# A change to a kernel

A Trainium2 kernel in raw Bass. Each change is traced through the code before it is run; then its result is given, and at the end why.

## The inputs

From the reference program:

~~~python
D_MODEL = 1024
BATCH = 1
SEQ = 512
DEPTH = 1
MIX_DIM = D_MODEL
RWKV_HEADS = 8
RWKV_HEAD_DIM = 64
RWKV_DIM = RWKV_HEADS * RWKV_HEAD_DIM
LORA_W = 64
LORA_A = 64
LORA_G = 128
DIFF_HEADS = 4
DIFF_HEAD_DIM = 64
DIFF_DIM = DIFF_HEADS * 2 * DIFF_HEAD_DIM
RWKV_COLS = 3 * RWKV_DIM + LORA_W + LORA_A + LORA_G
DIFF_COLS = 3 * DIFF_DIM
IN_COLS = RWKV_COLS + DIFF_COLS
Q_BLOCK = 128
D_FF = 2816
CONV_WIDTH = 3
DECAY_SCALE = math.exp(-0.5)
RWKV_LN_EPS = 64e-5
NORM_EPS = 1e-6
SUBLN_EPS = 1e-5
NEG_INF = -1e30
D_CONV = D_MODEL // 2
D_POOL = D_MODEL // 2
D_SC = D_MODEL // 2
CONV_A_K = 31
SC_K = 3
POOL_WINDOWS = (2, 4, 8, 16)
N_POOL_GROUPS = len(POOL_WINDOWS)
POOL_GROUP_DIM = D_POOL // N_POOL_GROUPS
POOL_OUT_DIM = D_MODEL // N_POOL_GROUPS
MAX_WINDOW = max(POOL_WINDOWS)
N_BRANCH = 3
PROJ_SPLITS = (D_CONV, 2 * D_CONV, 2 * D_CONV + D_POOL, 2 * D_CONV + D_POOL + D_SC,
               2 * D_CONV + D_POOL + 2 * D_SC, 2 * D_CONV + D_POOL + 3 * D_SC)
def setup_inputs(seed=0):
    out = dict(first_inputs(seed))
    for name, value in second_inputs(seed + 1).items():
        if name != "x":
            out[name + "_2"] = value
    return out
def setup_inputs(seed=0):
    import zlib
    import numpy as np
    out = dict(_drawn_inputs(seed))
    spreads = {}
    factors = {'k_k': 6.963,
     'ln_x_b': 4.177,
     'lambda_q1': 5.401,
     'conv_b': 2.723,
     'norm_mix_g_2': 3.634,
     'conv_a_b_2': 21.926,
     'ln_a_g_2': 34.076,
     'ln_a_b_2': 30.727,
     'pool_scale_2': 7.391,
     'norm_x_g_2': 8.0,
     'norm_mem_g_2': 8.0,
     'norm_ffn_g_2': 4.288,
     'b_rg_2': 29.867,
     'b_re_2': 49.485,
     'norm_f_g_2': 7.901}
    for name, (base, spread) in spreads.items():
        noise = np.random.default_rng([zlib.crc32(name.encode()), seed]).standard_normal(out[name].shape)
        drawn = base * np.exp(spread * noise) if base else spread * noise
        out[name] = __import__('jax').numpy.asarray(drawn.astype(out[name].dtype))
    for name, factor in factors.items():
        out[name] = (out[name] * factor).astype(out[name].dtype)
    return out
~~~

## The kernel

This version passes the check below. Parts that the changes do not touch are left out, as marked.

~~~python
import math
from contextlib import ExitStack
import concourse.bass as bass
from concourse import mybir
F32 = mybir.dt.float32
F32R = mybir.dt.float32r
ALU = mybir.AluOpType
ACT = mybir.ActivationFunctionType
AX = mybir.AxisListType
P = 128
D = 1024
S = 512
KT = D // P
TT = S // P
# ... lines 15 to 19 left out
DECAY_SCALE = math.exp(-0.5)
LAM_INIT = 0.8 - 0.6 * math.exp(-0.3 * 0)
# ... lines 22 to 24 left out
RING = 4
# ... lines 26 to 38 left out
NBLK, NTILE = _b, _t
# ... lines 40 to 49 left out
PCOLS = [("ln_attn_pre", 8), ("mu", 14), ("w_decay0", 4), ("w_iclr0", 4), ("k_k", 4), ("k_a", 4), ("r_k", 4),
# ... lines 51 to 53 left out
         ("w_router", KT * 20), ("b_router", 20), ("lam", 4 * HD)]
CCOLS = [("ident", P), ("ones", P), ("blk", P), ("eps", 8), ("alibi", S), ("mask_nr", 2 * HD), ("mask_lv", LEVELS * HD),
         ("reset", S), ("spare", S), ("id64", HD), ("invcnt", 4 * POOL_PAD), ("rank", 4),
# ... lines 57 to 66 stand in the diff
        out[name] = (at, w)
        at += w
    return out, at
PO, NPAR = offsets(PCOLS)
CO, NCST = offsets(CCOLS)
def build(nc, xT, memT, wstream, params, consts, lora, poolw, normf, out):
    with ExitStack() as ctx:
# ... lines 74 to 76 left out
        KB = 1024
        def at(name, shape, offset, dt=F32):
            assert offset + 4 * math.prod(shape) <= nc.sbuf_usable_end, name
            return nc.alloc_sbuf_tensor_at(name, [P, *shape], dt, offset=offset)
        top_of = {}
        def sb(name, shape, dt=F32):
            top_of[name] = top[0]
# ... lines 84 to 88 left out
        wl = at("wl", [RING, KT, 2, P], top_of["raw"], F32R)
        cst = sb("cst", [NCST])
# ... lines 91 to 96 left out
        sml = sb("sml", [64])
        rs, sd = sml[:, 0:4], sml[:, 4:8]
        lam_d, lam_e, lam_n, g08 = sml[:, 8:10], sml[:, 10:12], sml[:, 12:13], sml[:, 13:14]
        kn = sml[:, 32:40].rearrange("p (t h) -> p t h", h=2)
        vn = sml[:, 40:48].rearrange("p (t h) -> p t h", h=2)
        hn = sml[:, 48:52]
        mx = sml[:, 16:20]
        nmx = sml[:, 20:24]
        den = sml[:, 24:28]
        rden = sml[:, 28:32]
# ... lines 107 to 111 left out
        ar = top[0]
# ... lines 113 to 119 left out
        QT = at("QT", [4, S], ar + 40 * KB)
        KD = at("KD", [4, S], xt_off)
        DV = at("DV", [TT, S], xt_off + 8 * KB)
        SC = at("SC", [2, 2, S], ar + 48 * KB)
        SQO = sq
        ring = top_of["raw"] + 16 * KB
        AT = at("AT", [TT, S], ring + 40 * KB)
        Wt = [at("Wr", [8, S], top_of["raw"]), at("Wx", [8, S], x_off)]
# ... lines 128 to 142 left out
        wo = [top_of["raw"], x_off]
        GTt = [at(f"GT{i}", [NCH, HD], wo[i] + 10 * KB) for i in range(2)]
# ... lines 145 to 150 stand in the diff
        yv = at("yv", [2, S], ar + 52 * KB)
        cpar = at("cpar", [64], ar + 56 * KB)
# ... lines 153 to 158 left out
        wrh = at("wrh", [KT, P], top_of["cst"] + 4 * CO["alibi"][0], F32R)
        wrl = at("wrl", [KT, P], top_of["cst"] + 4 * CO["alibi"][0] + 4 * KB, F32R)
# ... lines 161 to 173 left out
        NF = at("NF", [D], top_of["pw"])
# ... lines 175 to 177 left out
        G1 = at("G1", [TT, 4, P], top_of["cst"] + 4 * CO["alibi"][0], F32R)
# ... lines 179 to 200 left out
        MGa = at("MGa", [4, S], top_of["cst"] + 4 * CO["alibi"][0])
# ... lines 202 to 214 left out
        mb = ctx.enter_context(nc.psum_tensor("mb", [P, 4, S], F32))
        def cs(name, a=0, b=None):
            o, w = CO[name]
            return cst[:, o + a:o + (w if b is None else b)]
# ... lines 219 to 221 left out
        ident, ones, blk = cs("ident"), cs("ones"), cs("blk")
# ... lines 223 to 231 left out
        dchain, achain = sem("dchain"), sem("achain")
        names = ("lam_dot lora_act at_sc at_mx at_e at_p at_t at_te at_o at_sq at_ss at_sd at_done rk_up rk_upg "
# ... lines 234 to 242 left out
        def in_beats(main, side, pairs=4):
            for ct in range(pairs):
                for beat in BEATS:
                    if beat in main:
                        main[beat](ct)
                    for name in SIDE.get(beat, ()):
                        if name in side:
                            side[name](ct + 1)
                        elif name[:-1] in side and name[-1].isdigit():
                            side[name[:-1]](TT * ct + int(name[-1]))
                        elif "head_" + name in side:
                            side["head_" + name](ct)
# ... lines 255 to 274 left out
        def score_of(u, c):
            i = u % TT
            w = (i + 1) * P
            return mb[:, 2 + c, P * (i == 1):P * (i == 1) + w]
        def turned_of(u):
            i = u % TT
            return mb[:, 2, P * (i == 1):P * (i == 1) + (i + 1) * P]
        block = ctx.enter_context(nc.Block())
        @block.sync
        def _(sp):
            first = CO["alibi"][0]
            sp.dma_start(par[:, :], params).then_inc(in_par, 16)
            sp.dma_start(cst[:, 0:first], consts[:, 0:first]).then_inc(in_par, 16)
# ... lines 288 to 292 left out
            sp.dma_start(cst[:, first:], consts[:, first:]).then_inc(in_rest, 16)
# ... lines 294 to 367 left out
        def _(pe):
            mm = nc.tensor.matmul
            def mm3(out_, a, b, start, stop):
                mm(out_, a[0], b[0], start=start, stop=False)
                mm(out_, a[0], b[1], start=False, stop=False)
                return mm(out_, a[1], b[0], start=False, stop=stop)
# ... lines 374 to 402 left out
            def norm_sums(r, nt=TT):
                pe.wait_ge(sq_used, KT * (r + 1))
                for t in range(nt):
                    last = mm(mb[:, 0, t:t + 1], sqa[:, t * P:(t + 1) * P], ones[:, 0:1], start=True, stop=True)
                last.then_inc(st_sum, 1)
            def norm_spread(r, nt=TT):
                pe.wait_ge(rs_ready, NARROW[r])
                for t in range(nt):
                    last = mm(mb[:, 1, t * P:(t + 1) * P], rs[:, t:t + 1].to_broadcast([P, P]), ident,
# ... lines 412 to 416 left out
            def raw_blocks(name, r):
                for b in range(2):
                    n, t = B0[name] + b, T0[name] + 2 * b
                    begin_block(n, t)
                    for k in range(KT):
# ... lines 422 to 428 left out
                        if b == 0 and r in SUMMED:
                            pe.wait_ge(sq_ready, KT * r + k + 1)
                            mm(mb[:, 0, :], ones, sq[:, k % 2, :], start=(k == 0),
                               stop=(k == KT - 1)).then_inc(sq_used, 1)
                        elif b == 0 and k == KT - 1:
                            pe.wait_ge(sq_used, KT * (r + 1))
                            mm(mb[:, 0, :], ones, sqa[:, :], start=True, stop=True).then_inc(st_sum, 1)
            def pair_sums(dst, src):
                for t in range(TT):
                    last = mm(dst[:, 2 * t:2 * t + 2], src[:, t * P:(t + 1) * P],
                              blk.rearrange("p (h c) -> p h c", h=2)[:, :, 0], start=True, stop=True)
                return last
            def pair_spread(dst, src):
                for t in range(TT):
                    for hh in range(2):
                        last = mm(dst[HD * hh:HD * hh + HD, t * P:(t + 1) * P],
                                  src[:, t, hh:hh + 1].to_broadcast([P, HD]), ident, start=True, stop=True)
# ... lines 446 to 462 left out
            def scores(u):
                h, i = divmod(u, TT)
                if u == 0:
                    pe.wait_ge(evac, 26)
                else:
                    pe.wait_ge(s["at_te"], u - (i == 1))
                    if i == 0:
# ... lines 470 to 489 stand in the diff
                    last = mm(mb[:, 2, t:t + 1], SQO[:, 0, t * P:(t + 1) * P], ones[:, 0:1], start=True, stop=True)
                last.then_inc(s["at_ss"], 1)
            def head_spread(h):
                pe.wait_ge(s["at_rr"], h + 1)
                for t in range(TT):
                    last = mm(mb[:, 2, t * P:(t + 1) * P], hn[:, t:t + 1].to_broadcast([P, P]), ident,
                              start=True, stop=True)
                last.then_inc(s["at_sp"], 1)
            def up(ct):
# ... lines 499 to 508 left out
                mm(bank(0, 1), lor[0:64, 0, c], LO[0:64, :], start=True, stop=True)
                mm(bank(1, 1), lor[64:128, 0, c], LO[64:128, :], start=True, stop=True).then_inc(s["rk_up"], 1)
            def up_gate(ct):
                if ct < 4:
                    pe.wait_ge(s["rk_sig"], ct + 1)
                    mm(bank(0, 1), lor[:, 1, ct * P:(ct + 1) * P], GLO[:, :], start=True,
# ... lines 515 to 518 left out
            def turned_in(ct, i, a):
                if i:
                    pe.wait_ge(s["rk_toke"], 4 * ct + i)
                for t in range(TT):
                    last = nc.tensor.transpose(acc[:, 3, t * P:(t + 1) * P], a(t), ident)
                last.then_inc(s["rk_tok"], 1)
            def bonus(ct):
                pe.wait_ge(s["rk_toke"], 4 * ct + 4)
                mm(acc[:, 3, :], blk, Wt[ct % 2][:, 3, :], start=True, stop=True).then_inc(s["rk_bsum"], 1)
            def products(hh, x, left):
                ps = hp(hh)
                for t in range(TT):
                    for c in range(2):
                        o = t * P + HD * c
                        last = mm(bank(hh, x)[hp(c), t * P:(t + 1) * P].rearrange("p (a j) -> p a j", a=2),
                                  left[ps, o:o + HD], AR[ps, t, :, hp(c)], start=True, stop=True)
                return last
            def nr(ct):
# ... lines 537 to 539 left out
                for hh in range(2):
                    ps = hp(hh)
                    for t in range(TT):
                        for c in range(2):
                            o = t * P + HD * c
                            last = mm(turn_bank(hh)[hp(c), t * HD:(t + 1) * HD], AR[ps, t, 0, hp(c)],
# ... lines 546 to 555 stand in the diff
                for hh in range(2):
# ... lines 557 to 562 stand in the diff
                        last = mm(out_[hp(c), t * HD:(t + 1) * HD], left(hp(c), t), right(hp(c), t),
                                  start=True, stop=True)
                return last
            def turn_t(hh):
                by_halves(turn_bank(hh), lambda p, t: Tm[p, hh, t, :],
                          lambda p, t: ident[p, p]).then_inc(s["rk_tt"], 1)
            def level(l):
                def run(ct):
# ... lines 571 to 575 left out
                    if l == 4:
                        turn(TT * ct)
                        turn(TT * ct + 1)
# ... lines 579 to 612 left out
            def wu(ct):
                for hh in range(2):
                    pe.wait_ge(s["rk_tte"], 12 * ct + 10 + hh + 1)
                    pe.wait_ge(s["rk_xe"], 2 * ct + hh + 1)
                    for t in range(TT):
                        for c in range(2):
                            last = mm(bank(hh, 0)[hp(c), t * P:(t + 1) * P], TTm[hp(c), hh, t, :],
                                      AXb[hp(c), t, hh].rearrange("p a b -> p (a b)"), start=True, stop=True)
                    last.then_inc(s["rk_wu"], 1)
            def gh(ct):
                for hh in range(2):
                    ps = hp(hh)
                    pe.wait_ge(s["rk_wue"], 2 * ct + hh + 1)
                    for c in range(NCH):
                        t, cp = c // 2, hp(c % 2)
                        g, h = slice(t * HD, (t + 1) * HD), slice(256 + t * HD, 256 + (t + 1) * HD)
                        mm(acc[ps, c % 2, g], WU[cp, hh, t, 0:HD], Btok[cp, t, ps], start=True, stop=True)
# ... lines 630 to 635 stand in the diff
                    for t in range(TT):
                        for hh in range(2):
                            last = mm(bank(c, 1)[hp(hh), t * HD:(t + 1) * HD], WU[hp(c), hh, t, 0:HD],
                                      NR[hp(c), hh, t, 1, :], start=True, stop=True)
                    last.then_inc(s["rk_z"], 1)
            def y1(ct):
                for t in range(TT):
                    for c in range(2):
                        for hh in range(2):
                            o = acc[hp(hh), c, t * HD:(t + 1) * HD]
                            mm(o, WU[hp(c), hh, t, HD:P], NR[hp(c), hh, t, 1, :], start=True, stop=False)
                            last = mm(o, Vtok[hp(c), t, hp(hh)], AKRK[hp(c), hh, t, 1, :], start=False,
                                      stop=True)
                last.then_inc(s["rk_y1"], 1)
            def enter(c):
                def run(ct):
# ... lines 652 to 654 left out
                    for hh in range(2):
                        ps = slice(HD * hh, HD * hh + HD)
                        last = mm(mb[ps, 0, 0:HD], GTt[ct % 2][ps, c - 1, :], STt[ct % 2][ps, c - 1, :],
# ... lines 658 to 668 left out
            def y(ct):
# ... lines 670 to 673 left out
                for c in range(1, NCH):
                    for hh in range(2):
                        last = mm(acc[hp(hh), y_bank(ct), c * HD:(c + 1) * HD], STt[ct % 2][hp(hh), c, :],
# ... lines 677 to 681 left out
            def mu(ct):
                pe.wait_ge(s["rk_ys"], ct + 1)
                mm(mean_bank(ct), blk, Wt[ct % 2][:, 0, :], start=True, stop=True).then_inc(s["rk_mu"], 1)
# ... lines 685 to 691 left out
            up(0)
            up_gate(0)
            def last_mu(ct):
                if ct == 3:
                    mu(ct)
                    head_spread(ct)
            def last_var(ct):
                if ct == 3:
# ... lines 700 to 706 stand in the diff
            for b in range(1, 4):
                n, t = B0["out"] + b, T0["out"] + 2 * b
# ... lines 709 to 716 left out
            def group(name, i, hidden, need=None, spread=None, first=0):
# ... lines 718 to 722 left out
                for b in range(first, hidden):
                    if spread is not None and b % 2 == 0:
                        spread(i, b // 2)
                    block_tiles(n_of(b), t0 + 2 * b, (B0[name] + b) % RING, (T0[name] + 2 * b) % 4,
                                need=need if b == first else None)
# ... lines 728 to 732 left out
            group("ffn", 0, 8, need=(xn_ready, 9), first=2)
# ... lines 734 to 738 left out
            def pooled(m):
# ... lines 740 to 743 left out
                mm(mb[:, 2 + m % 2, :], pw[:, m // 2, (m % 2) * P:(m % 2 + 1) * P], PL[:, m // 2, :],
# ... lines 745 to 761 left out
            for b in range(4):
                n, t = B0["gate"] + 10 + b, T0["gate"] + 24 + 2 * b
                block_tiles(n, t, n % RING, t % 4)
                if b == 0:
                    pe.wait_ge(s["la_in"], 1)
                    mm(mb[:, 0, :], ones, sqa[:, :], start=True, stop=True).then_inc(s["la_mu"], 1)
                elif b == 1:
                    pe.wait_ge(s["la_sum"], 4)
                    for x in range(TT):
                        last = mm(mb[:, 1, x:x + 1], sqa[:, x * P:(x + 1) * P], ones[:, 0:1], start=True,
                                  stop=True)
                    last.then_inc(s["la_var"], 1)
                elif b == 2:
                    pe.wait_ge(s["la_rr"], 1)
                    for y in range(TT):
                        last = mm(mb[:, 1, y * P:(y + 1) * P], hn[:, y:y + 1].to_broadcast([P, P]), ident,
# ... lines 778 to 794 left out
            def x_scores(u):
                h, i = divmod(u, TT)
# ... lines 797 to 799 left out
                for k in range(2):
                    last = mm(x_bank(u), QX[:, 2 * h + k, i * P:(i + 1) * P], KX[:, 2 * h + k, :],
                              start=(k == 0), stop=(k == 1))
                last.then_inc(s["xs_sc"], 1)
            def x_turn(u):
# ... lines 805 to 807 left out
                for j in range(2):
                    last = nc.tensor.transpose(mb[:, 2 + u % 2, j * P:(j + 1) * P], PX[:, u % 2, j * P:(j + 1) * P],
                                               ident)
                last.then_inc(s["xs_t"], 1)
            def x_out(h):
# ... lines 813 to 815 left out
                for v in range(2):
                    for j in range(2):
                        last = mm(acc[:, v, :], VX[:, j, h * 256 + v * P:h * 256 + (v + 1) * P], PTx[:, j, :],
# ... lines 819 to 841 left out
            for t in range(TT):
                last = nc.tensor.transpose(acc[:, t, 0:P], LGT[:, t * P:(t + 1) * P], ident)
            last.then_inc(s["rt_lg"], 1)
            def spread_gate(i, e):
# ... lines 846 to 849 left out
                for t in range(TT):
                    last = mm(mb[:, 2 + e % 2, t * P:(t + 1) * P], gcur[:, t, e:e + 1].to_broadcast([P, P]), ident,
# ... lines 852 to 881 left out
            def gathered(i, first=False, last_group=False):
# ... lines 883 to 885 left out
                def turn_hidden(b):
# ... lines 887 to 891 left out
                    nc.tensor.transpose(mb[:, 2 + b % 2, 0:P], tmp[:, b % 2, P:2 * P], ident).then_inc(s["f_ht"], 1)
# ... lines 893 to 938 left out
            for q in range(8):
# ... lines 940 to 943 left out
                for k in range(4):
                    last = nc.tensor.transpose(mb[:, 2 + q % 2, k * P:(k + 1) * P],
                                               XTG[:, 4 * half + k, t * P:(t + 1) * P], ident)
                last.then_inc(s["f_tok"], 1)
            pe.wait_ge(s["f_mask"], 1)
            for t in range(TT + 1):
                for j in range(min(t + 1, TT)):
                    last = mm(mb[:, 0, t * 16:(t + 1) * 16], (uptor if j == t else onesr)[:, :],
# ... lines 952 to 970 left out
            with pe.Else():
                gathered(0, first=True)
# ... lines 973 to 976 left out
        def _(act):
            actv = nc.scalar.activation
            chain_n = [0]
            def link(ins):
                chain_n[0] += 1
                ins.then_inc(achain, 1)
                act.wait_ge(achain, chain_n[0])
# ... lines 984 to 1022 left out
            def square(q, src):
# ... lines 1024 to 1026 left out
            def norm_root(r, nt=TT, preload=True):
                if preload:
                    actv(sml[:, 60:61], cs("eps", 0, 1), ACT.Sqrt)
                if r in WIDE:
# ... lines 1031 to 1034 left out
                    actv(sqa[:, :], mb[:, 0, :], ACT.Sqrt, bias=cs("eps", 0, 1), scale=1.0 / D).then_inc(sd_ready, 1)
                    return
                else:
                    act.wait_ge(st_sum, OTHERS[r])
                    sums = mb[:, 0, 0:nt]
                actv(sd[:, 0:nt], sums, ACT.Sqrt, bias=cs("eps", 0, 1), scale=1.0 / D).then_inc(sd_ready, 1)
# ... lines 1041 to 1047 left out
            for k in range(KT):
# ... lines 1049 to 1051 left out
                square(k, XT[:, k, :])
# ... lines 1053 to 1060 left out
            for b in range(13):
                if 0 < b < 10:
                    ahead(B0["in"] + b)
                if b == 10:
# ... lines 1065 to 1068 left out
                    actv(lam_e, lam_d, ACT.Exp).then_inc(s["lora_act"], 1)
                    act.wait_ge(s["rk_kk"], 1)
                    actv(Wt[0][:, 5, :], Wt[0][:, 4, :], ACT.Square).then_inc(s["rk_ksq"], 1)
                elif b == 11:
                    act.wait_ge(s["rk_kss"], 1)
                    actv(kn, mb[:, 1, 8:16].rearrange("p (t h) -> p t h", h=2), ACT.Sqrt).then_inc(s["rk_ksd"], 1)
                    actv(sml[:, 60:61], cs("eps", 0, 1), ACT.Exp)
                for t in (2 * b, 2 * b + 1):
# ... lines 1077 to 1079 left out
                    elif t < 18:
                        direct(t, QT[:, t - 14, :], acc[:, t % 4, :], 0.125)
                    elif t < 22:
                        direct(t, KD[:, t - 18, :], acc[:, t % 4, :])
                    else:
                        c, j = divmod(t - 22, 2)
                        direct(t, DV[:, 2 * j:2 * j + 2, c * 256:(c + 1) * 256],
# ... lines 1087 to 1096 stand in the diff
                h, i = divmod(u, TT)
                act.wait_ge(s["at_t"], u + 1 + (i == 0))
                if i == 0 and h:
                    act.wait_ge(s["at_o"], h)
                actv(AT[:, 0:i + 1, i * P:(i + 1) * P], turned_of(u).rearrange("p (a b) -> p a b", b=P),
                     ACT.Copy).then_inc(s["at_te"], 1)
            def head_square(h):
                act.wait_ge(s["at_o"], h + 1)
                actv(SQO[:, 0, :], mb[:, 3, :], ACT.Square).then_inc(s["at_sq"], 1)
            def head_root(h):
                act.wait_ge(s["at_ss"], h + 1)
                actv(hn, mb[:, 2, 0:TT], ACT.Sqrt, bias=cs("eps", 1, 2), scale=1.0 / P).then_inc(s["at_sd"], 1)
            def gbuf(ct):
                return ev[:, ct % 2, 2:S + 2]
            def up(ct):
                if ct < 4:
                    W = Wt[ct % 2]
                    act.wait_ge(s["rk_up"], ct + 1)
                    actv(W[:, 0, :], bank(0, 1), ACT.Tanh, bias=pr("w_decay0", ct), scale=0.5)
                    actv(W[:, 1, :], bank(1, 1), ACT.Tanh, bias=pr("w_iclr0", ct), scale=0.5).then_inc(s["rk_sig"], 1)
            def up_gate(ct):
# ... lines 1118 to 1126 left out
            def exps(ct):
                if ct < 4:
                    W = Wt[ct % 2]
                    act.wait_ge(s["rk_cum"], 2 * ct + 1)
                    actv(W[:, 6, :], W[:, 2, :], ACT.Exp).then_inc(s["rk_exp"], 1)
# ... lines 1132 to 1138 stand in the diff
                if ct < 4:
                    act.wait_ge(s["rk_kss"], ct + 1)
                    actv(kn, mb[:, 1, 8:16].rearrange("p (t h) -> p t h", h=2), ACT.Sqrt).then_inc(s["rk_ksd"], 1)
# ... lines 1142 to 1151 left out
            def turned_t(l):
                def run(ct):
# ... lines 1154 to 1165 left out
                    elif l < LEVELS - 1:
                        if l == 2:
                            actv(sml[:, 60:61], cs("eps", 0, 1), ACT.Exp)
                        if l < 4:
                            exp(TT * ct + l - 2)
                        else:
                            turned(TT * ct)
                            turned(TT * ct + 1)
# ... lines 1174 to 1176 left out
                    elif l == LEVELS - 1:
                        ax(ct)
                        turned_t(LEVELS)(ct)
                        exp(TT * ct + 2)
                return run
            def wu(ct):
# ... lines 1183 to 1189 left out
            def mu(ct):
# ... lines 1191 to 1193 left out
            def var(ct):
                act.wait_ge(s["rk_var"], ct + 1)
                actv(vn, var_bank(ct)[:, 0:2 * TT].rearrange("p (t h) -> p t h", h=2), ACT.Sqrt, bias=cs("eps", 2, 3),
                     scale=1.0 / HD).then_inc(s["rk_sd"], 1)
            def affine(ct):
                W = Wt[ct % 2]
# ... lines 1200 to 1209 stand in the diff
            def last_var(ct):
                if ct == 3:
                    var(ct)
# ... lines 1213 to 1222 stand in the diff
                    act.wait_ge(sq_used, q - 1)
                actv(sq[:, q % 2, :], acc[:, t % 4, :], ACT.Square).then_inc(sq_ready, 1)
# ... lines 1225 to 1233 left out
            for m in range(KT):
                act.wait_ge(x_ready, m + 1)
                raw_upper(2, m, "ln_ffn_pre")
                square(16 + m, XT[:, m, :])
# ... lines 1238 to 1243 left out
            def group(name, i, hidden):
# ... lines 1245 to 1248 left out
                for b in range(hidden + 4):
# ... lines 1250 to 1261 left out
                    if b >= hidden and k == 2 and name == "ffn":
                        for m in (2 * (b - hidden), 2 * (b - hidden) + 1):
                            act.wait_ge(s["acc_added"], m + 1)
                            square(24 + m, Fo[:, m, :])
# ... lines 1266 to 1269 left out
            for m in range(KT):
                act.wait_ge(x_ready, 8 + m + 1)
                raw_upper(4, m, "norm_mix")
                square(32 + m, XT[:, m, :])
# ... lines 1274 to 1300 left out
            for b in range(4):
# ... lines 1302 to 1312 left out
                elif b == 1:
                    actv(sml[:, 60:61], cs("eps", 0, 1), ACT.Sqrt)
                    act.wait_ge(s["la_var"], 1)
                    actv(hn, mb[:, 1, 0:TT], ACT.Sqrt, bias=cs("eps", 0, 1),
                         scale=2.0 / D).then_inc(s["la_sd"], 1)
                elif b == 2:
                    for c in range(4):
                        act.wait_ge(s["la_y"], c + 1)
                        actv(CA[:, c, :], CA[:, c, :], ACT.Silu, bias=pr("ln_a_b", c),
# ... lines 1322 to 1328 left out
            for k in range(KT):
                square(40 + k, MT[:, k, :])
# ... lines 1331 to 1336 left out
            for m in range(KT):
                act.wait_ge(x_ready, 16 + m + 1)
                square(48 + m, XT[:, m, :])
# ... lines 1340 to 1357 left out
            def x_exp(u):
                act.wait_ge(s["xs_mx"], u + 1)
                actv(EXx[:, u % 2, :], x_bank(u), ACT.Exp, bias=nmx[:, u % 4:u % 4 + 1],
                     accum_out=den[:, u % 4:u % 4 + 1]).then_inc(s["xs_e"], 1)
            def x_parts(b):
                for m in (2 * b, 2 * b + 1):
                    act.wait_ge(x_ready, 24 + m + 1)
                    actv(XRH[:, m, :], XT[:, m, :], ACT.Copy).then_inc(s["rx_hi"], 1)
                    square(56 + m, XT[:, m, :])
# ... lines 1367 to 1369 left out
            def x_turned(u):
                h, i = divmod(u, TT)
# ... lines 1372 to 1453 left out
            for x in range(2):
                a, e = ((1, 2), (11, 12))[x]
                act.wait_ge(s["rt_sub"], 1 + x)
                actv(rt[:, e, :], rt[:, a, :], ACT.Exp).then_inc(s["rt_exp"], 1)
# ... lines 1458 to 1468 left out
            def row_sums(first, per):
                for t in range(TT):
                    act.wait_ge(s["xf_ready"], first + per * (t + 1))
                    link(actv(sq[:, :, :].rearrange("p a b -> p (a b)"), XTK[:, t, :], ACT.Square,
                              accum_out=fss[:, t:t + 1]))
                    link(actv(fsd[:, t:t + 1], fss[:, t:t + 1], ACT.Sqrt, bias=cs("eps", 0, 1), scale=1.0 / D))
                    act.nop().then_inc(s["fs_ready"], 1)
            chained = chain_n[0]
            with act.If(crowded > 0):
# ... lines 1478 to 1482 left out
                actv(sml[:, 63:64], cs("eps", 0, 1), ACT.Sqrt)
# ... lines 1484 to 1490 left out
            with act.Else():
                act.nop().then_inc(s["f_ye"], 1)
                actv(sml[:, 62:63], cs("eps", 0, 1), ACT.Silu)
                gathered(0, first=True)
# ... lines 1495 to 1499 left out
        def _(dve):
            v = nc.vector
            state = {"sem": dchain, "base": 0, "n": 0}
            def link(ins):
                state["n"] += 1
                ins.then_inc(state["sem"], 1)
                dve.wait_ge(state["sem"], state["base"] + state["n"])
# ... lines 1507 to 1604 left out
            for t, dst in enumerate(dsts):
# ... lines 1606 to 1610 left out
                v.scalar_tensor_tensor(out=dst, in0=tmp[:, t % 2, :], scalar=pr("mu", t), in1=e[:, 2:S + 2],
# ... lines 1612 to 1619 left out
            v.tensor_reduce(lam_d, tmp[:, 0, 0:128].rearrange("p (a b) -> p a b", a=2), AX.X,
# ... lines 1621 to 1624 left out
            link(v.tensor_scalar(lam_n, lam_n, -LAM_INIT, None, ALU.add))
            link(v.tensor_scalar(g08, pr("subln", 0), 1.0 - LAM_INIT, None, ALU.mult))
            link(v.tensor_scalar(pr("k_a", 0, 4), pr("k_a", 0, 4), 0.5, None, ALU.mult))
# ... lines 1628 to 1662 stand in the diff
                dve.wait_ge(s["at_sd"], h + 1)
                v.reciprocal(hn, hn).then_inc(s["at_rr"], 1)
            def decay(ct):
                if ct < 4:
# ... lines 1667 to 1669 left out
                    v.tensor_tensor_scan(W[:, 2, :], cs("reset"), W[:, 0, :], 0.0, ALU.mult, ALU.add).then_inc(s["rk_cum"], 1)
# ... lines 1671 to 1687 left out
            def scaled(ct):
# ... lines 1689 to 1702 left out
            def hats(ct):
# ... lines 1704 to 1710 left out
            def hat_r(ct):
# ... lines 1712 to 1717 left out
            def hat(ct):
                if ct == 4:
                    dve.wait_ge(s["at_t"], 16)
# ... lines 1721 to 1728 left out
            def more_in(ct):
# ... lines 1730 to 1733 left out
            def last_in(ct):
# ... lines 1735 to 1737 left out
            def ends(ct):
# ... lines 1739 to 1744 left out
            def bonus(ct):
                dve.wait_ge(s["rk_bsum"], ct + 1)
                v.tensor_tensor(BON[:, :], acc[:, 3, :], V[:, ct, :], ALU.mult).then_inc(s["rk_bonus"], 1)
                link(v.tensor_tensor(GTt[ct % 2][:, :, :], cs("id64").unsqueeze(1).to_broadcast([P, NCH, HD]), pc_of(ct),
                                     ALU.mult))
            def masked(dst, hh, x):
                mask = cs("mask_nr").unsqueeze(1).to_broadcast([P, TT, P])
# ... lines 1752 to 1755 left out
            def lv(l):
                return cs("mask_lv", l * HD, (l + 1) * HD).unsqueeze(1).to_broadcast([P, TT, HD])
            def nr(ct):
                key_hat(ct)
                keys(ct + 1)
                for hh in range(2):
# ... lines 1762 to 1765 left out
                    v.tensor_tensor(Tm[:, hh], Qm[:, hh], cs("id64").unsqueeze(1).to_broadcast([P, TT, HD]),
                                    ALU.add).then_inc(s["rk_tm"], 1)
            def ak(ct):
                if ct:
                    mu(ct - 1)
# ... lines 1771 to 1776 stand in the diff
                        dve.wait_ge(s["rk_q"], 12 * ct + 2 * l + hh + 1)
                        v.tensor_tensor(Qm[:, hh], by_tok(bank(hh, 0)[:, 0:TT * HD]), lv(l),
                                        ALU.mult).then_inc(s["rk_qm"], 1)
                    if ct and l == 2:
                        var(ct - 1)
# ... lines 1782 to 1789 stand in the diff
                        att_weights(TT * ct)
                    if l == 4:
# ... lines 1792 to 1798 left out
                    if l == 1:
                        if ct:
# ... lines 1801 to 1807 stand in the diff
                dve.wait_ge(s["rk_hs"], ct + 1)
                g2 = GT[:, :, :].rearrange("p (t a) j -> p a t j", a=2)
# ... lines 1810 to 1832 left out
            def mu(ct):
# ... lines 1834 to 1840 left out
            def normed(ct, step):
                W = Wt[ct % 2]
                if step == 0:
                    dve.wait_ge(s["rk_vs"], 2 * ct + 1)
                    v.tensor_tensor(W[:, 1, :], W[:, 1, :], mb[:, 1, :], ALU.mult).then_inc(s["rk_vs"], 1)
# ... lines 1846 to 1851 stand in the diff
                    head_norm(ct)
# ... lines 1853 to 1858 stand in the diff
            keys_by_norm(0)
            decay(0)
            scaled(0)
            hats(0)
            hat_r(0)
# ... lines 1864 to 1871 stand in the diff
            v.tensor_tensor(R[:, 3, :], Wt[1][:, 1, :], ev[:, 1, 2:S + 2], ALU.mult).then_inc(s["rk_done"], 1)
            dve.wait_ge(s["rk_done"], 4)
# ... lines 1874 to 2291 left out
            def weighted(h, t):
                weights = 12 if h else -(-(NBLK - t) // RING)
                dve.wait_ge((loaded_2nd if h else loaded)[t], 16 * weights + 16)
# ... lines 2295 to 2361 left out
def pack(inputs):
# ... lines 2363 to 2410 left out
    mu = cols(g["mu_shift"][0])
# ... lines 2412 to 2442 left out
def constants():
# ... lines 2444 to 2450 left out
    eps = np.broadcast_to(np.array([[1e-6, 1e-5, 64e-5] + [0.0] * 5]), (P, 8))
# ... lines 2452 to 2473 left out
~~~

## The check

Each version is built for the chip and then run in the instruction-level simulator with its race detector on. The run must end, and the outputs must be finite and agree with the reference within bounds. A version can fail by a data race, a semaphore race, a deadlock, NaN or inf, wrong values, a read of memory that it has not written, or a refusal by the build. The simulator fills memory that was never written with NaN and refuses most reads of bytes that still belong to an earlier tile.

## Change 1, to the kernel above

~~~diff
--- before.py
+++ after.py
@@ -57,10 +57,10 @@
          ("upto", P), ("count", P), ("token", 2 * TT), ("base", 16)]
 BEATS = ["nr", "ak", "l1", "l2", "l3", "l4", "l5", "x", "wu", "gh", "s2", "s3", "y1", "s4", "s5", "s6", "s7",
          "y", "mu", "var"]
-SIDE = {"l1": ["scores0", "scores1"], "l2": ["max1"], "l3": ["weights1"], "l4": ["scores2"], "x": ["weights2"],
-        "wu": ["turn2", "turned2"], "s2": ["up", "max3"], "s3": ["decay", "up_gate", "exp3", "exps"],
-        "s4": ["weights3", "scaled"], "s5": ["turn3", "turned3", "hats", "hat_r"], "s6": ["out", "square", "hat"],
-        "s7": ["sums", "more"], "y": ["root"], "mu": ["ends"]}
+SIDE = {"l1": ["scores0", "scores1"], "l3": ["weights1"], "l4": ["scores2"], "x": ["weights2"],
+        "wu": ["turned2"], "s2": ["up", "max3"], "s3": ["decay", "up_gate", "exps", "exp3", "root_table"],
+        "s4": ["scaled", "hats"], "s5": ["hat_r", "weights3", "turn3", "turned3"], "s6": ["out", "square", "hat"],
+        "s7": ["out_2nd", "sums", "more"], "y": ["root"], "mu": ["ends"]}
 def offsets(cols):
     at, out = 0, {}
     for name, w in cols:
@@ -145,6 +145,9 @@
         STt = [at(f"ST{i}", [NCH, HD], wo[i] + 8 * KB) for i in range(2)]
         HSt = [at(f"HS{i}", [NCH, HD], wo[i] + 14 * KB) for i in range(2)]
         Fo = at("Fo", [KT, S], ar + 32 * KB)
+        far = at("far", [S], top_of["cst"] + 4 * CO["alibi"][0], F32R)
+        slopes = at("slopes", [P], ar + 56 * KB, F32R)
+        inv = at("inv", [2, 2, P], ar + 56 * KB + 512)
         HH = at("HH", [KT, S], ar, F32R)
         HL = at("HL", [KT, S], ar + 16 * KB, F32R)
         gl = at("gl", [2, S], ar + 48 * KB)
@@ -470,20 +473,32 @@
                         pe.wait_ge(s["at_done"], h)
                 w = (i + 1) * P
                 for c in range(2):
-                    last = mm(score_of(u, c), QT[64 * c:64 * c + 64, h, i * P:(i + 1) * P],
-                              KD[64 * c:64 * c + 64, h, 0:w], start=True, stop=True)
+                    mm(score_of(u, c), QT[64 * c:64 * c + 64, h, i * P:(i + 1) * P],
+                       KD[64 * c:64 * c + 64, h, 0:w], start=True, stop=False)
+                    last = mm(score_of(u, c), slopes[:, :], far[:, S - w:S], start=False, stop=True)
                 last.then_inc(s["at_sc"], 1)
             def turn(u):
                 pe.wait_ge(s["at_p"], u + 1 + (u % TT == 0))
                 for j in range(u % TT + 1):
-                    last = nc.tensor.transpose(turned_of(u)[:, j * P:(j + 1) * P], SC[:, u % 2, 0, j * P:(j + 1) * P], ident)
+                    for c in range(2):
+                        last = mm(turned_of(u)[:, j * P:(j + 1) * P], SC[:, u % 2, c, j * P:(j + 1) * P],
+                                  inv[:, u % 2, c, :], start=(c == 0), stop=(c == 1))
                 last.then_inc(s["at_t"], 1)
-            def head_out(h):
+            def out_part(h, js):
                 pe.wait_ge(s["at_te"], TT * (h + 1))
-                for j in range(TT):
+                for j in js:
                     last = mm(mb[:, 3, j * P:S], DV[:, j, h * P:(h + 1) * P], AT[:, j, j * P:S],
                               start=(j == 0), stop=(j == TT - 1))
-                last.then_inc(s["at_o"], 1)
+                    if j == TT - 1:
+                        last.then_inc(s["at_o"], 1)
+            def head_out(h):
+                out_part(h, (0,) if h < 3 else range(TT))
+            def head_out_2nd(h):
+                if h < 3:
+                    out_part(h, (1,))
+            def last_sums(h):
+                if h == 3:
+                    head_sums(h)
             def head_sums(h):
                 pe.wait_ge(s["at_sq"], h + 1)
                 for t in range(TT):
@@ -546,10 +561,11 @@
                                       BT[ps, o:o + HD], start=True, stop=True)
                     last.then_inc(s["rk_q"], 1)
                 if ct:
-                    head_spread(ct - 1)
+                    out_part(ct - 1, (2, 3))
             def ak(ct):
                 if ct:
                     mu(ct - 1)
+                    head_sums(ct - 1)
                 else:
                     pe.wait_ge(s["rk_g"], 1)
                 pe.wait_ge(s["rk_hat"], 3 * ct + 2)
@@ -557,6 +573,8 @@
                     if hh and ct:
                         pe.wait_ge(s["rk_d"], ct)
                     products(hh, 1, KH).then_inc(s["rk_ak"], 1)
+                if ct:
+                    head_spread(ct - 1)
             def by_halves(out_, left, right):
                 for t in range(TT):
                     for c in range(2):
@@ -630,6 +648,8 @@
                         mm(acc[ps, c % 2, h], Btok[cp, t, ps], WU[cp, hh, t, HD:P], start=True, stop=False)
                         last = mm(acc[ps, c % 2, h], Ktok[cp, t, ps], Vtok[cp, t, ps], start=False, stop=True)
                     last.then_inc(s["rk_gh"], 1)
+                    if hh == 0:
+                        turn(TT * ct + 2)
                 scores(TT * ct + 3)
                 pe.wait_ge(s["rk_bonus"], ct + 1)
                 for c in range(2):
@@ -700,7 +720,7 @@
                     var(ct)
             main = {"nr": nr, "ak": ak, "wu": wu, "gh": gh, "y1": y1, "y": y, "mu": last_mu, "var": last_var}
             main |= {f"l{l}": level(l) for l in range(1, LEVELS)} | {f"s{c}": enter(c) for c in range(2, NCH)}
-            in_beats(main, {"scores": scores, "turn": turn, "head_out": head_out, "head_sums": head_sums,
+            in_beats(main, {"scores": scores, "turn": turn, "head_out": head_out, "head_out_2nd": head_out_2nd, "head_sums": last_sums,
                             "up": up, "up_gate": up_gate})
             var_spread(3)
             out_first(MIXED[3:])
@@ -1087,10 +1107,12 @@
                                acc[:, t % 4, :].rearrange("p (a b) -> p a b", a=2))
             def exp(u):
                 w = (u % TT + 1) * P
-                act.wait_ge(s["at_mx"], u + 1)
+                act.wait_ge(s["at_mx"], u + 1 + (u % TT == 0))
+                if u >= 2:
+                    act.wait_ge(s["at_t"], u - 1)
                 for c in range(2):
                     x = 2 * (u % 2) + c
-                    last = actv(SC[:, u % 2, c, 0:w], SC[:, u % 2, c, 0:w], ACT.Exp, bias=nmx[:, x:x + 1],
+                    last = actv(SC[:, u % 2, c, 0:w], score_of(u, c), ACT.Exp, bias=nmx[:, x:x + 1],
                                 accum_out=den[:, x:x + 1])
                 last.then_inc(s["at_e"], 1)
             def turned(u):
@@ -1132,7 +1154,6 @@
                     actv(W[:, 7, :], W[:, 2, :], ACT.Exp, scale=-1.0)
                     act.wait_ge(s["rk_cum"], 2 * ct + 2)
                     actv(W[:, 3, :], W[:, 3, :], ACT.Exp).then_inc(s["rk_exp"], 1)
-                    actv(sml[:, 60:61], cs("eps", 0, 1), ACT.Sqrt)
                 else:
                     split_hi(13, 16 * (13 // RING + 1), TILES_TO[13 - RING])
             def roots(ct):
@@ -1200,10 +1221,20 @@
                 act.wait_ge(s["rk_vs"], 2 * ct + 2)
                 actv(W[:, 1, :], W[:, 1, :], ACT.Identity, bias=pr("ln_x_b", ct),
                      scale=pr("ln_x_w", ct)).then_inc(s["rk_sd"], 1)
+            def root_table(ct):
+                actv(sml[:, 60:61], cs("eps", 0, 1), ACT.Sqrt)
+            def last_square(h):
+                if h == 3:
+                    head_square(h)
+            def last_root(h):
+                if h == 3:
+                    head_root(h)
             def before_mu(ct):
                 key_square(ct + 1)
                 if ct:
+                    head_square(ct - 1)
                     mu(ct - 1)
+                    head_root(ct - 1)
             def last_mu(ct):
                 if ct == 3:
                     mu(ct)
@@ -1213,10 +1244,11 @@
             up(0)
             up_gate(0)
             exps(0)
+            root_table(0)
             main = {"ak": before_mu, "wu": wu, "gh": gh, "mu": last_mu, "var": last_var}
             main |= {f"l{l}": turned_t(l) for l in range(1, LEVELS)}
-            in_beats(main, {"exp": exp, "turned": turned, "head_square": head_square, "head_root": head_root,
-                            "up": up, "up_gate": up_gate, "exps": exps})
+            in_beats(main, {"exp": exp, "turned": turned, "head_square": last_square, "head_root": last_root, "up": up,
+                            "up_gate": up_gate, "exps": exps, "root_table": root_table})
             def taken_out(t, dst, q):
                 act.wait_ge(acc_ready, t + 1)
                 if q >= 2:
@@ -1628,35 +1660,29 @@
             v.tensor_scalar(pr("w_decay0", 0, 8), pr("w_decay0", 0, 8), 0.5, None, ALU.mult).then_inc(s["lora_act"], 1)
             v.tensor_scalar(GLO[:, :], GLO[:, :], 0.5, 0.5, ALU.mult, ALU.add).then_inc(s["lora_act"], 1)
             lowered[0] = B0["out"] + 3
-            def att_scaled(u):
-                h, i = divmod(u, TT)
-                w = (i + 1) * P
-                slope = 2.0 ** (-8.0 * (h + 1) / 4)
+            def att_max(u):
+                i = u % TT
+                w, first = (i + 1) * P, P * (i == 1)
                 dve.wait_ge(s["at_sc"], u + 1 + (i == 0))
                 if u >= 2:
-                    dve.wait_ge(s["at_t"], u - 1)
-                for c in range(2):
-                    link(v.scalar_tensor_tensor(out=SC[:, u % 2, c, 0:w], in0=cs("alibi", S - w, S), scalar=slope,
-                                                in1=score_of(u, c), op0=ALU.mult, op1=ALU.add))
-            def att_top(u):
-                w = (u % TT + 1) * P
+                    dve.wait_ge(s["at_e"], u - 1)
                 x = slice(2 * (u % 2), 2 * (u % 2) + 2)
-                link(v.tensor_reduce(mx[:, x], SC[:, u % 2, :, 0:w], AX.X, ALU.max))
+                link(v.tensor_reduce(mx[:, x], mb[:, 2:4, first:first + w], AX.X, ALU.max))
                 v.tensor_scalar(nmx[:, x], mx[:, x], -1.0, None, ALU.mult).then_inc(s["at_mx"], 1)
-            def att_max(u):
-                att_scaled(u)
-                att_top(u)
+            def slopes_of(h):
+                return v.tensor_scalar(slopes[:, :], ident, 2.0 ** (-8.0 * (h + 1) / 4), None, ALU.mult)
             def att_weights(u):
-                w, x = (u % TT + 1) * P, 2 * (u % 2)
-                a, b = SC[:, u % 2, 0, 0:w], SC[:, u % 2, 1, 0:w]
+                x = 2 * (u % 2)
                 dve.wait_ge(s["at_e"], u + 1)
                 link(v.reciprocal(rden[:, x:x + 2], den[:, x:x + 2]))
                 link(v.tensor_scalar(rden[:, x + 1:x + 2], rden[:, x + 1:x + 2], lam_n, None, ALU.mult))
-                link(v.tensor_scalar(a, a, rden[:, x:x + 1], None, ALU.mult))
-                v.scalar_tensor_tensor(out=a, in0=b, scalar=rden[:, x + 1:x + 2], in1=a, op0=ALU.mult,
-                                       op1=ALU.add).then_inc(s["at_p"], 1)
+                for c in range(2):
+                    last = v.tensor_scalar(inv[:, u % 2, c, :], ident, rden[:, x + c:x + c + 1], None, ALU.mult)
+                last.then_inc(s["at_p"], 1)
             def head_norm(h):
                 dve.wait_ge(s["at_sp"], h + 1)
+                if h < 3:
+                    slopes_of(h + 1)
                 link(v.tensor_scalar(tmp[:, 0, :], mb[:, 2, :], g08, None, ALU.mult))
                 v.tensor_tensor(OO[:, h, :], mb[:, 3, :], tmp[:, 0, :], ALU.mult).then_inc(s["at_done"], 1)
             def head_root(h):
@@ -1771,6 +1797,8 @@
                 for hh in range(2):
                     dve.wait_ge(s["rk_ak"], 2 * ct + hh + 1)
                     masked(AKRK, hh, 1)
+                if ct:
+                    head_root(ct - 1)
             def level(l):
                 def run(ct):
                     for hh in range(2):
@@ -1782,8 +1810,7 @@
                     if l == 2:
                         key_root(ct + 1)
                         att_max(TT * ct)
-                    if l == 5:
-                        att_scaled(TT * ct + 2)
+                        att_max(TT * ct + 1)
                     if l == 3:
                         if ct:
                             normed(ct - 1, 0)
@@ -1801,7 +1828,7 @@
                             head_norm(ct - 1)
                         ends(ct)
                     if l == 5:
-                        att_top(TT * ct + 2)
+                        att_max(TT * ct + 2)
                 return run
             def gh(ct):
                 GT, ST, HS = GTt[ct % 2], STt[ct % 2], HSt[ct % 2]
@@ -1846,6 +1873,9 @@
                 else:
                     dve.wait_ge(s["rk_sd"], 2 * ct + 2)
                     v.tensor_tensor(R[:, ct, :], W[:, 1, :], ev[:, ct % 2, 2:S + 2], ALU.mult).then_inc(s["rk_done"], 1)
+            def last_root(h):
+                if h == 3:
+                    head_root(h)
             def last_mu(ct):
                 if ct == 3:
                     mu(ct)
@@ -1853,6 +1883,8 @@
             def last_var(ct):
                 if ct == 3:
                     var(ct)
+            v.tensor_copy(far[:, :], cs("alibi"))
+            slopes_of(0)
             dve.wait_ge(acc_ready, 20)
             keys(0)
             key_root(0)
@@ -1864,8 +1896,7 @@
             hat(0)
             main = {"nr": nr, "ak": ak, "x": bonus, "gh": gh, "y1": y1, "y": y, "mu": last_mu, "var": last_var}
             main |= {f"l{l}": level(l) for l in range(1, LEVELS)} | {f"s{c}": enter(c) for c in range(2, NCH)}
-            in_beats(main, {"max": att_max, "weights": att_weights, "head_root": head_root,
-                            "decay": decay, "hat_r": hat_r, "scaled": scaled, "hats": hats, "hat": hat, "ends": last_in, "more": more_in})
+            in_beats(main, {"max": att_max, "weights": att_weights, "head_root": last_root, "decay": decay, "hat_r": hat_r, "scaled": scaled, "hats": hats, "hat": hat, "ends": last_in, "more": more_in})
             dve.wait_ge(s["rk_vs"], 7)
             link(v.tensor_tensor(Wt[1][:, 1, :], Wt[1][:, 1, :], mb[:, 1, :], ALU.mult))
             link(v.tensor_scalar(Wt[1][:, 1, :], Wt[1][:, 1, :], pr("ln_x_w", 3), pr("ln_x_b", 3), ALU.mult, ALU.add))
~~~

### Trace

1. Hunks in order.
 - SIDE: `max1` and `turn2` are removed, `hats` moves s5→s4, `weights3` s4→s5, and `exp3` now follows `exps`. `root_table` and `out_2nd` are new.
 - New tensors: `far` (2 KB, at the alibi bytes), `slopes` (512 B at ar+56 KB), `inv` (2 KB at ar+56.5 KB).
 - PE: a second matmul in `scores`; `turn` becomes two matmuls with `inv`; `head_out` is split. `head_sums` and `head_spread` move to `ak`, and `turn(4ct+2)` moves into `gh`.
 - ACT: `exp` reads PSUM banks 2 and 3; square and root move to `before_mu`; the Sqrt preload moves.
 - DVE: `att_max` reads PSUM, `att_weights` writes `inv`, `slopes_of` is new, `head_root` moves to `ak`, and both maxes are issued at l2.

2. Arithmetic of `scores`. `slopes` is ident times 2^(-2(h+1)), so `slopes.T @ far` equals slope times alibi per row. This matches the removed `scalar_tensor_tensor`, columns S-w:S included. The slopes 2^-2 to 2^-8 are powers of two. Off-diagonal products are 0 times a finite mask. Start is True on QK and False on the bias, both on the same columns of one bank, so the bias accumulates. Both operands of the added matmul are F32R and the output is fp32 in PSUM. The row strips (64, then 128) are issued in turn on PE, and c=0 and c=1 use banks 2 and 3.

3. Arithmetic of `turn`. `SC.T @ diag(rden_c)` summed over c gives (a·r0 + b·r1) transposed, with r1 already multiplied by `lam_n`. This equals the old value. Each j restarts at c=0. The start clears the bank's bits but not the data of earlier j, and those groups are finished. Closed.

4. Who writes `far` and `slopes` before PE reads them? `v.tensor_copy(far[:, :], cs("alibi"))` and `slopes_of(0)` carry no increment, but they precede `hats(0)` and later DVE instructions. PE `ak(0)` waits `rk_hat` 2 before `scores(0)` at l1. The Trainium skill gives DVE a strict FIFO queue, so that later increment covers them. `far` starts at the alibi address with the same size, an exact in-place element copy. DVE must already have waited for `in_rest`; that wait would be in left-out lines. The old first use of that DMA's bytes on DVE was also after this point (`cs("reset")` in `decay(0)`), so this stays a real unknown.

5. Is `slopes` overwritten while PE reads it? `head_norm(h)` waits `at_sp` h+1. That is incremented by `head_spread(h)`, which PE issues after `scores(4h+3)`. Then `slopes_of(h+1)` runs, followed by the `at_done` increment. PE `scores(4(h+1))` waits `at_done` h+1. For h=0: scores(3) in gh, spread in ak(1), head_norm(0) at l1, scores(4) after at_done 1. Closed in both directions.

6. PSUM banks 2/3, first head.
 - scores(0) uses columns 0:128 and scores(1) 128:384. att_max(0) waits at_sc 2, so PE has left both banks.
 - exp(0) waits at_mx 2, so DVE has finished both reads before ACT reads. exp(1) also waits at_mx 2.
 - turn(0) waits at_p 2, which follows at_e 2. turned(0) waits at_t 2. scores(2) waits at_te 2, att_max(2) at_sc 3, exp(2) at_mx 3, turn(2) at_p 3, scores(3) at_te 3.
 - At u=4: scores(4) waits at_te 4 and at_done 1, scores(5) at_te 4, att_max(4) at_sc 6, exp(4) at_mx 6. At u=15: at_te 15, at_sc 16, at_mx 16, at_p 16.
 No two engines meet in a bank.

7. Slots by u%2. exp(u) waits at_t u-1, so turn(u-2) has finished with SC; for u=2 that is at_t 1. The same wait implies at_p, so den's old readers are done. att_weights(u) waits at_e u+1, which lies behind at_t u-1, so `inv[u%2]` is free. att_max(u) waits at_e u-1, so exp(u-2) has read nmx. The removed DVE wait on at_t is thereby replaced. The links order rden before `inv`.

8. Does the split head output lose its accumulation? Part 0 goes at s6, part 1 at s7, parts 2 and 3 in the next `nr`. Only another start in bank 3 could clear its bits. Before the change bank 3 held the head output from s6 until `head_norm` at l1, so a writer in between would already have destroyed it. Next scores wait at_done. `at_o` rises only at j=3, once per head: h<3 in nr, h=3 at s6. AT's overwrite by turned(4(h+1)) waits at_o h+1. Closed.

9. Circular wait in `ak`, ct=1?
 - ACT: key_square(2) (after DVE `keys(2)` in nr), head_square(0) on at_o 1 (PE nr), mu(0), head_root(0).
 - PE: mu(0), head_sums(0) on at_sq 1, products, head_spread(0) on at_rr 1.
 - DVE: mu(0), masked on rk_ak 3 and 4, head_root(0) on at_sd 1.
 head_square precedes ACT's mu, head_sums precedes the products, and rk_ak precedes head_spread. No cycle. For ct=3 the `last_*` wrappers at s6, s7 and y, with head_spread(3) in last_mu, keep the old order.

10. Circular wait for u=2 and u=3?
 - ACT finishes `wu` for both halves before turned(2) waits at_t 3. PE issues turn(2) in gh after half 0, needing at_p 3 from DVE at beat x and exp(2) from l5. Half 1 then waits rk_wue, already given. scores(3) waits at_te 3 from turned(2).
 - DVE max3 is at s2, ACT exp(3) at s3 after `exps`, which waits for `decay` in the same DVE beat. DVE weights3 is at s5, and PE turn(3) and ACT turned(3) are at s5.
 At l2, ACT exp(0) needs max1, now in DVE's l2 body; its scores came at l1. No cycle.

11. Does `hats` one beat earlier matter? Its order after `scaled` stays, and exps(ct+1) is at s3. Its body is left out, so buffer hazards against PE s4/s5 cannot be checked beyond that.

12. SBUF place. SC ends at ar+56 KB. slopes and inv reach ar+58.5 KB. `cpar` is at ar+56 KB too. Earlier tenants and the writer of cpar are left out. SQO is used in `ak` instead of s6/s7: same bytes, read after at_sq. Other tenants of `sq` are unseen.

13. Operands. The `tensor_reduce` input `mb[:, 2:4, first:first+w]` gives [P,2] into mx[:, x], one PSUM input, SBUF output. ACT reads PSUM legally. `inv` and `slopes` come from ident in SBUF. The dispatch names resolve: `out_2nd` to `head_out_2nd`, `root_table` directly with ct+1.

14. Weighing. No fault follows from the printed lines. The riskiest new access is ACT and DVE reading scores straight from shared banks 2 and 3, closed by `act.wait_ge(s["at_mx"], u + 1 + (u % TT == 0))` with the at_sc wait. What remains is the unseen in_rest wait and the tenants around ar+56 KB. The forecast is a pass.

Verdict before the run: it passes the check (chance of passing: 77 in 100).

### Result

The version passed the check. It also gave the right result on a Trainium2 chip.

## Why change 1 passed

A near version failed with a data race:

~~~text
PsumBankConflict: PSUM bank conflict (core 0): DVE READ(mb) and the earlier Activation READ(mb) both use PSUM bank 6, partitions 0-31, and nothing orders them: the earlier instruction is Activation instruction #87 and engine DVE is only synchronized with Activation instructions through #85.
Prior Instruction I-11864 : ACT Activation wait:S[at_mx]>=1 out=[dt.float32@SC_73_set:[[2048, 128], [1, 128]], dt.float32@sml_59_set+24:[[64, 128], [1, 1]]] in=[dt.float32@mb_set+1024:[[2048, 128], [1, 128]], dt.float32@sml_59_set+20:[[64, 128], [1, 1]], 1, 0] func=ActivationFunctionType.Exp 
[cut]
~~~

From that version to this one:

~~~diff
--- before.py
+++ after.py
@@ -58,5 +58,5 @@
 BEATS = ["nr", "ak", "l1", "l2", "l3", "l4", "l5", "x", "wu", "gh", "s2", "s3", "y1", "s4", "s5", "s6", "s7",
          "y", "mu", "var"]
-SIDE = {"l1": ["scores0", "scores1"], "l2": ["max1"], "l3": ["weights1"], "l4": ["scores2"], "x": ["weights2"],
+SIDE = {"l1": ["scores0", "scores1"], "l3": ["weights1"], "l4": ["scores2"], "x": ["weights2"],
         "wu": ["turned2"], "s2": ["up", "max3"], "s3": ["decay", "up_gate", "exps", "exp3", "root_table"],
         "s4": ["scaled", "hats"], "s5": ["hat_r", "weights3", "turn3", "turned3"], "s6": ["out", "square", "hat"],
@@ -1108,5 +1108,5 @@
             def exp(u):
                 w = (u % TT + 1) * P
-                act.wait_ge(s["at_mx"], u + 1)
+                act.wait_ge(s["at_mx"], u + 1 + (u % TT == 0))
                 if u >= 2:
                     act.wait_ge(s["at_t"], u - 1)
@@ -1811,4 +1811,5 @@
                         key_root(ct + 1)
                         att_max(TT * ct)
+                        att_max(TT * ct + 1)
                     if l == 3:
                         if ct:
~~~

The easiest break is head start. `scores(0)` and `scores(1)` put two score tiles into the same banks (`P * (i == 1)`), so DVE's `att_max(1)` still has to read `mb[:, 2:4, ...]` after `att_max(0)` has raised `at_mx` to 1. Since this change ACT's `exp` reads `score_of(u, c)` from those banks, where the earlier kernel's `exp` read `SC` in SBUF and `u + 1` was enough.

The near version shows the break. Its Activation waits `S[at_mx]>=1`, reads `mb_set+1024` (third bank of `mb`, reported as PSUM bank 6) and takes its bias at `sml_59_set+20`, which is `nmx` column 0. That fits `exp(0)`, c=0. The DVE read is not named; it is likely `att_max(1)`'s `tensor_reduce`.

Here `act.wait_ge(s["at_mx"], u + 1 + (u % TT == 0))` makes `exp(0)` wait for 2 and `exp(4)` for 6, after both reduces. `att_max(TT * ct + 1)` now follows `att_max(TT * ct)` inside l2. Whether the wait alone, with `max1` left in `SIDE`, would have sufficed is not run.

The deciding rule is in the message and in the Trainium skill's PSUM page: two engines may not touch one bank and quadrant unordered, two reads included. The chip run is given as right.

The trace in hindsight. Step 6 decided it: exp(0) waits at_mx 2, "so DVE has finished both reads before ACT reads", the very point where the near version fails. Step 10 correctly placed max1 in DVE's l2 body. Step 4 rested on a left-out `in_rest` wait and took queue order as completion order for `far` and `slopes`; step 11 left the body of `hats` open; step 12 left other tenants near ar+56 KB and of `sq` open. The simulator pass settles these for the checker, and the correct chip run shows no harm in that run, without proving any of them for every timing.

To carry over. When a consumer on a second engine is moved from an SBUF copy to the PSUM bank itself, check that its wait count covers every read the first engine still makes of that bank and that nothing else orders behind the consumer, other columns and pure reads included, especially where two tiles share the bank.
